# A change to a kernel

A Trainium2 kernel in raw Bass. Each change is traced through the code before it is run; then its result is given, and at the end why.

## The inputs

From the reference program:

~~~python
D_MODEL = 1024
BATCH = 1
SEQ = 256
DEPTH = 2
N_MIXERS = 2
GRID_W = 64
S5_WIDTH = D_MODEL // 2
S5_GROUP = 16
S5_STATE = 64
S5_GROUPS = S5_WIDTH // S5_GROUP
DT_MIN = 1e-3
DT_MAX = 1e-1
N_HEADS = 16
HEAD_DIM = D_MODEL // N_HEADS
WIN_ROWS_MAX = 8
WIN_COLS = 16
Q_COL_BLOCK = 16
COL_BAND = Q_COL_BLOCK + WIN_COLS
N_COL_BLOCKS = GRID_W // Q_COL_BLOCK
N_GROUPS = 4
EXPERTS_PER_GROUP = 8
TOP_K_IN_GROUP = 2
EXPERT_FF = D_MODEL // 4
PLE_DIM = 256
N_S5_LAYERS = (DEPTH + 1) // 2
N_NAT_LAYERS = DEPTH // 2
RMS_EPS = 1e-6
MASK_VALUE = -1e30
kernel_name = "hybrid_s5_natten_hmoe_encoder"
~~~

The reference program's inputs, by name, type and shape:

~~~text
x: float32 [1, 256, 1024]
p: float32 [2, 1, 256, 256]
norm_mix: float32 [2, 1024]
norm_ffn: float32 [2, 1024]
norm_ple: float32 [2, 1024]
s5_w_in: float32 [1, 1024, 512]
s5_lam_re: float32 [1, 2, 32, 64]
s5_lam_im: float32 [1, 2, 32, 64]
s5_log_dt: float32 [1, 2, 32]
s5_b_re: float32 [1, 2, 32, 64, 16]
s5_b_im: float32 [1, 2, 32, 64, 16]
s5_c_re: float32 [1, 2, 32, 16, 64]
s5_c_im: float32 [1, 2, 32, 16, 64]
s5_d: float32 [1, 512]
s5_w_out: float32 [1, 512, 2048]
nat_w_qkv: float32 [1, 1024, 3072]
nat_q_norm: float32 [1, 64]
nat_k_norm: float32 [1, 64]
nat_rpb: float32 [1, 16, 15, 31]
nat_w_o: float32 [1, 1024, 1024]
moe_w_group: float32 [2, 1024, 4]
moe_b_group: float32 [2, 4]
moe_w_expert: float32 [2, 1024, 32]
moe_b_expert: float32 [2, 32]
moe_w_gate: float32 [2, 4, 8, 1024, 256]
moe_w_up: float32 [2, 4, 8, 1024, 256]
moe_w_down: float32 [2, 4, 8, 256, 1024]
ple_w_proj: float32 [2, 256, 1024]
ple_w_gate: float32 [2, 1024, 1024]
~~~

## The kernel

This version passes the check below. Parts that the changes do not touch are left out, as marked.

~~~python
import math
from contextlib import ExitStack
import concourse.bass as bass
from concourse import mybir
F32 = mybir.dt.float32
F32R = mybir.dt.float32r
U32 = mybir.dt.uint32
I32 = mybir.dt.int32
ALU = mybir.AluOpType
ACT = mybir.ActivationFunctionType
AX = mybir.AxisListType
P = 128
D = 1024
T = 256
TT = T // P
KD = D // P
# ... lines 17 to 21 left out
NH, HD, GW, ROWS = 16, 64, 64, 4
NPR = NH // 2
# ... lines 24 to 30 left out
NE = NG * EG
# ... lines 32 to 45 left out
def program(nc, I, out):
    ctx = ExitStack()
    with ctx:
        sems = {}
        def S(name):
            if name not in sems:
                sems[name] = ctx.enter_context(nc.semaphore(name))
            return sems[name]
        base = 16512
        addr = [base]
        def at(name, shape, dtype, off):
            return nc.alloc_sbuf_tensor_at(name, shape, dtype, offset=off)
# ... lines 58 to 82 left out
        rstd = new("rstd", [P, 4])
# ... lines 84 to 91 left out
        x = at("x", [P, TT, D], F32, A0)
        A_H = A0 + 8192
        hhi = at("hhi", [P, TT, KD, P], F32R, A_H)
        hlo = at("hlo", [P, TT, KD, P], F32R, A_H + 8192)
        A_XG = A_H + 16384
        xg = at("xg", [P, KD, 2 * T], F32, A_XG)
        hf = at("hf", [P, TT, KD, P], F32, A_XG + 8192)
        hsq = at("hsq", [P, TT, D], F32, A_H)
        hT = at("hT", [P, KD, T], F32, A_XG)
        A_HI = A_XG + 32768
        A_O = A_HI + 32768
        ohi = at("ohi", [P, D], F32R, A_H)
        olo = at("olo", [P, D], F32R, A_H + 4096)
# ... lines 105 to 108 left out
        h = at("h", [P, TT, D], F32, A_O)
# ... lines 110 to 114 left out
        A_W = A_S + 2048 + 4096
# ... lines 116 to 118 left out
        A_R = A_W + 5632
        RS = 6144
        assert A_R + 4 * RS * 4 <= 229368
        ring = [at(f"ring{s}", [P, RS], F32, A_R + s * RS * 4) for s in range(4)]
        ring += [at(f"ring{4 + s}", [P, RS], F32, A_XG + 16384 + s * RS * 4) for s in range(2)]
        S_OV = 5
        PS = ctx.enter_context(nc.psum_tensor("PS", [P, 8, 512], F32))
        ubias = nc.dram_tensor("ubias", (NH, ROWS * UDC * ROWS), F32, kind="Internal").ap()
# ... lines 127 to 129 left out
        items = []
        def item(s, *parts):
            items.append((s, parts))
            return len(items) - 1
        IT = {}
        IT["w_in"] = item(0, (0, I["s5_w_in"][0].rearrange("(k p) n -> p k n", p=P)))
        wo_s5 = I["s5_w_out"][0].rearrange("(k p) n -> p k n", p=P)
        IT["w_out"] = [item(0, (0, wo_s5[:, :, 0:D])), item(1, (0, wo_s5[:, :, D:2 * D]))]
        moe_item = []
        def moe_items(i, order_):
            moe_item.append(len(items))
# ... lines 141 to 158 left out
        IT["qkv"] = [item((3 + n) % 4, (0, wq[:, :, 512 * n:512 * n + 512])) for n in range(6)]
# ... lines 160 to 164 left out
        for n, (s, _) in enumerate(items):
# ... lines 166 to 169 left out
        dense = [IT["ple"][0][0], IT["ple"][0][2]] + IT["qkv"] + [IT["ple"][1][0], IT["ple"][1][2]]
        done = {IT["w_in"]: ("s5_T", 3)}
        done.update({n: ("glu_done", 4) for n in IT["w_out"]})
        for i in range(2):
            done.update({moe_item[i] + e: ("d_done", 2 * (NP * i + e // 2) + 2) for e in range(NE)})
            done.update({n: ("split_done", 4 * dense.index(n if n in dense else IT["ple"][i][0]) + 4)
                         for n in IT["ple"][i]})
        done.update({n: ("split_done", 4 * dense.index(n) + 4) for n in IT["qkv"]})
        done.update({n: ("wo_done", c + 3) for c, n in enumerate(IT["wo"])})
# ... lines 179 to 182 left out
        for i in range(2):
            for e in range(NE):
                s_ = items[moe_item[i] + e][0]
                cnt_[s_] = cnt_.get(s_, 0) + 1
                nth_moe[moe_item[i] + e] = cnt_[s_]
        def arrived(eng, n):
            eng.wait_ge(loaded[items[n][0]], 80 * nth[n])
        def later_arrived(eng, n):
            eng.wait_ge(later[items[n][0]], 32 * nth_moe[n])
# ... lines 192 to 194 left out
        def down_arrived(eng, n):
            eng.wait_ge(down_loaded[items[n][0]], 16 * nth_moe[n])
# ... lines 197 to 203 left out
        NI = {0: 0, 2: 1, 3: 2, 5: 3}
        x_part = (S("glu_used"), S("wo_used"))
        O1 = A_R + RS * 4
        A_T = A_R + 2 * RS * 4
        s5W = at("s5W", [P, 2, SG, L, SH], F32, A_XG)
        s5V = at("s5V", [P, 2, SG, L, SH], F32, A_HI)
# ... lines 210 to 213 left out
        hsq0 = at("hsq0", [P, TT, D], F32, A_XG)
# ... lines 215 to 221 left out
        rpt = at("rpt", [NH, 2 * WR - 1, 2 * WC - 1], F32, A_S + 4096)
        ubt = at("ubt", [NH, ROWS, UDC, ROWS], F32, A_S)
        dec = at("dec", [P, SG, NC_], F32, O1 + 16384)
        craw = at("craw", [P, 2, 4, 2, SP_], F32, A_R + 16384)
        cT = at("cT", [P, 2, SG, SH], F32, A_R + 16384 + 4096)
# ... lines 227 to 241 left out
        sc = [at(f"sc{n}", [P, SG, NC_], F32, a_) for n, a_ in
              enumerate((A_R + 16384, A_R + 20480, A_O, A_O + 4096, A_H + 12288, O1 + 20480))]
        ys = at("ys", [P, L, 8, SH], F32, A_XG + 24576)
        yT = [at(f"yT{n}", [P, SW // P, T], F32, A_XG + 4096 * n) for n in range(5)]
        glu = [at(f"glu{n}", [P, 512], F32, A_XG + 20480 + 2048 * n) for n in range(2)]
        RX = A_W
        wr = at("wr", [P, KD, NE + NG], F32, A_W + 4096)
        rbias = at("rbias", [P, NE + NG], F32, A_W + 5248)
        lg = at("lg", [P, TT, 40], F32, RX)
        gmx = at("gmx", [P, TT, 8], F32, RX + 320)
        gix = at("gix", [P, TT, 8], U32, RX + 384)
        emx = at("emx", [P, TT, 8], F32, RX + 448)
        eix = at("eix", [P, TT, 8], U32, RX + 512)
        gf = at("gf", [P, TT], F32, RX + 576)
        eid = at("eid", [P, TT, 2], F32, RX + 608)
        gex = at("gex", [P, TT, NG], F32, RX + 640)
        gsum = at("gsum", [P, TT], F32, RX + 672)
        dlt = at("dlt", [P, TT], F32, RX + 704)
        e21 = at("e21", [P, TT], F32, RX + 736)
        wgt = at("wgt", [P, TT, 2], F32, RX + 768)
        ngm = at("ngm", [P, TT], F32, RX + 800)
        den = at("den", [P, TT], F32, RX + 832)
        most = at("most", [1, 8], F32, RX + 864)
        pen = at("pen", [P, TT, NE], F32, RX + 896)
        ml = at("ml", [P, TT, NE], F32, RX + 1152)
        eq = at("eq", [P, TT, 2, NE], F32, RX + 1408)
        low = at("low", [P, TT, 2, NE], F32, RX + 1920)
        ptmp = at("ptmp", [P, TT, 2, NE], F32, RX + 1920)
        mb = at("mb", [P, TT, 2, NE], F32R, RX + 2432)
        msk, below = mb[:, :, 0], mb[:, :, 1]
# ... lines 272 to 288 stand in the diff
        qkw8 = at("qkw8", [P, 1], F32, A_W + 1248)
        mx = at("mx", [P, 4, NB_], F32, A_W + 1056)
        rs = at("rs", [P, 4, NB_], F32, A_W + 1120)
        rr = at("rr", [P, 4, NB_], F32, A_W + 1184)
        rawh = [at(f"rawh{d}", [P, KD, T], F32R, A_O if d == 1 else A_XG) for d in range(3)]
        rawl = [at(f"rawl{d}", [P, KD, T], F32R, A_HI + 24576 if d == 1 else A_XG + 8192) for d in range(3)]
        xsq = at("xsq", [P, TT, D], F32, A_HI)
        dwh = at("dwh", [P, 4, 2, 512], F32R, A_XG + 16384)
        ringr = [at(f"ringr{s}", [P, KD, 512], F32R, A_R + s * RS * 4) for s in range(4)]
        x_whole = (S("x_added"), S("ple_used"), S("x_added"))
        x_base = (0, 0, 4)
        def norm_of(n):
            return 0 if n in IT["ple"][0] else 1 if n in IT["qkv"] else 2
        def dense_w(n, c):
            s = items[n][0]
            return (ring[s][:, 1024 * c:1024 * c + 1024].rearrange("p (k n) -> p k n", k=2),
                    ringr[s][:, 2 * c:2 * c + 2, :])
        pT = at("pT", [P, 2, T], F32, A_H + 12288)
        sg = [at(f"sg{n}", [P, 512], F32, A_H + 2048 + 2048 * n) for n in range(2)]
        pr = [at(f"pr{n}", [P, 512], F32, A_H + 6144 + 2048 * n) for n in range(2)]
        xo = at("xo", [P, KD, CAP], F32, A_O)
        selTo = at("selTo", [CAP, T], F32, A_H)
        oo = at("oo", [CAP, D], F32, A_H + 1024)
        slu = at("slu", [CAP, FF], F32, A_H + 5120)
# ... lines 313 to 345 left out
        def store(eng, n, rows):
            c, t = divmod(n, 2)
            cs = slice(512 * c, 512 * c + 512)
            eng.wait_ge(S("ple_used"), 4 + n + 1)
            for r in rows:
                eng.dma_start(by_rows(out[0], r)[:, t, cs], x[r::ROWS, t, cs]).then_inc(S("stored"), 16)
        @block.sync
        def _(sp):
            def load(n):
                s, parts = items[n]
# ... lines 356 to 358 left out
                for j, (c, src, *rows) in enumerate(parts):
# ... lines 360 to 362 left out
                    dst = ring[s][:, c:c + w] if not rows else ring[s][rows[0]::ROWS, c:c + w]
                    if len(src.shape) == 3:
                        dst = dst.rearrange("p (k n) -> p k n", k=src.shape[1])
                    sp.dma_start(dst, src).then_inc(loaded[s], 80 - 16 * (len(parts) - 1) if j == 0 else 16)
            def load_gate_up(n):
                s, (gate_, up_, down_) = items[n]
# ... lines 369 to 373 left out
            def load_pair(n):
                i, e = (0, n - moe_item[0]) if n < moe_item[1] else (1, n - moe_item[1])
                if not in_halves(n):
                    sp.wait_ge(S("gu_done"), NP * i + e // 2 - 2)
                    for m in (n, n + 1):
                        s, (gate_, up_, down_) = items[m]
# ... lines 380 to 382 left out
                for half in range(2):
                    sp.wait_ge(S("gu_done" if half else "gu_half"), NP * i + e // 2 - 2)
                    for m in (n, n + 1):
                        s, (gate_, up_, down_) = items[m]
                        cs = slice(1024 * half, 1024 * half + 1024)
                        sem = later[s] if half else loaded[s]
                        sp.dma_start(ring[s][:, 0:2048][:, cs], gate_[1][:, cs]).then_inc(sem, 16 if half else 64)
                        sp.dma_start(ring[s][:, 2048:4096][:, cs], up_[1][:, cs]).then_inc(sem, 16)
            def load_down(n, first):
                s, (gate_, up_, down_) = items[n]
                if not first:
                    name, value = done[prev[n]]
                    sp.wait_ge(S(name), value)
                sp.dma_start(ring[s][:, 4096:6144], down_[1]).then_inc(down_loaded[s], 16)
# ... lines 397 to 400 left out
            for c, nm in enumerate(("s5_b_re", "s5_b_im")):
# ... lines 402 to 408 left out
            for c, nm in enumerate(("s5_c_re", "s5_c_im")):
# ... lines 410 to 413 left out
                         allow_slow_non_contiguous=True).then_inc(S("d_loaded"), 16)
            sp.wait_ge(S("uT_part"), 4)
            sp.dma_start(ud.rearrange("(k p) t -> p k t", p=P),
                         uT[:, :, :, :].rearrange("p k s c -> p k (s c)")).then_inc(S("u_moved"), 16)
            sp.wait_ge(S("u_moved"), 16)
            uv = ud.rearrange("(g h) (s c) -> s h g c", h=SH, s=L)
            for s in range(L):
                sp.dma_start(us[SH * s:SH * s + SH, :, :], uv[s]).then_inc(S("u_moved"), 16)
            load_router(sp, 0)
            for i in range(2):
                sp.dma_start(gT[:, i, :], I["norm_ffn"][i].rearrange("(p k) -> p k", k=KD)).then_inc(S("gT_loaded"), 16)
            for d, v_ in enumerate((I["norm_ple"][0], I["norm_mix"][1], I["norm_ple"][1])):
                sp.dma_start(gT[:, 2 + d, :], v_.rearrange("(k p) -> p k", p=P),
                             allow_slow_non_contiguous=True).then_inc(S("gT_loaded"), 16)
            load(IT["w_out"][0])
            sp.wait_ge(S("dec_ready"), 2)
            sp.wait_ge(S("ctab_ready"), 1)
            sp.wait_ge(S("prod_ready"), 2)
            load(IT["w_out"][1])
            sp.wait_ge(S("y_done"), 2)
            for i in range(2):
                m0 = moe_item[i]
                for e in range(6):
                    if items[m0 + e][0] == 4:
# ... lines 438 to 446 stand in the diff
                    if p >= 4:
                        load_down(m0 + 2 * p - 2, False)
                        load_down(m0 + 2 * p - 1, False)
                wviews = [I["moe_w_gate"][i].rearrange("g j (p k) n -> p (g j) (k n)", k=KD),
                          I["moe_w_up"][i].rearrange("g j (p k) n -> p (g j) (k n)", k=KD),
                          I["moe_w_down"][i].rearrange("g j (p k) n -> p (g j) (k n)", k=2)]
                def more(n):
                    sp.wait_ge(S(f"ov_free{i}"), n + 1)
                    e = n % NE
                    for c, w in enumerate(wviews):
                        sp.dma_start(ring[S_OV][:, 2048 * c:2048 * c + 2048],
                                     w[:, bass.ds(e, 1), :].rearrange("p e n -> p (e n)"))\
                            .then_inc(S(f"ov_loaded{i}"), 16)
                for n in (IT["ple"][i][1], IT["ple"][i][0], IT["ple"][i][2]):
                    load(n)
                if i == 0:
                    load(IT["qkv"][0])
                sp.wait_ge(S("d_done"), 2 * NP * (i + 1))
                overflow(sp, i, more, lambda: sp.sem_inc(S(f"ov_free{i}"), 1),
                         lambda: sp.wait_ge(S(f"ov_free{i}"), NOV + 1))
                if i == 0:
                    for n in IT["qkv"][1:] + IT["wo"]:
                        load(n)
            for n in range(4):
# ... lines 471 to 473 left out
        def _(pool):
# ... lines 475 to 502 left out
            def norm_pow(n):
                pool.wait_ge(S("ms_ready"), NI[n] + 1)
                m = slice(2 * (NI[n] % 2), 2 * (NI[n] % 2) + TT)
                pool.tensor_tensor(rstd[:, m], ms[:, m], mhalf[:, 0:TT], ALU.pow).then_inc(S("rstd_ready"), 1)
# ... lines 507 to 547 left out
            for n in range(8):
                q, c = divmod(n % 4, 2)
                g0 = slice(16 * q, 16 * q + 16)
                dst = (s5W if n < 4 else s5V)[:, c, g0]
                minus = c == (0 if n < 4 else 1)
                pool.wait_ge(S("prod_ready"), n + 1)
                pool.tensor_tensor(dst, dst, tmp[n % 2][:, :, :, :], ALU.subtract if minus else ALU.add)\
# ... lines 555 to 584 left out
                    link(pool.affine_select(out=m, in_=m, compare_op=ALU.is_ge, fill=MASKV,
                                            base=base_ + 4 * sign * c0,
                                            pattern=[[0, j1 - j0], [4 * sign, c1 - c0], [0, ROWS]],
                                            channel_multiplier=-sign))
                keep(0, 1, 0, BC, 1, 4 * WC // 2 + 3)
                keep(0, 1, WC, BC, -1, 4 * (WC // 2 - 1))
                keep(1, 3, 0, BC, 1, 3)
                keep(1, 3, 0, BC, -1, 4 * (WC - 1))
                keep(3, 4, 0, WC, 1, 3 - 4 * WC // 2)
                keep(3, 4, 0, BC, -1, 4 * (WC + WC // 2 - 1))
            norm_pow(3)
            pool.wait_ge(S("x_ready"), 3)
            for j in range(NB_):
                for par in range(2):
                    for rq in range(ROWS):
                        off = par * ROWS * UDC * ROWS + rq * UDC * ROWS + ROWS * (QC * j - BAND[j])
                        src = bass.AP(ubias.tensor, off,
                                      [[ROWS, QC], [2 * ROWS * UDC * ROWS, NPR], [1, P]])
                        pool.dma_start(bias[64 * par + rq:64 * par + 64:ROWS, :, j, :], src)\
                            .then_inc(S("bias_loaded"), 16)
            pool.wait_ge(S("bias_loaded"), 16 * NB_ * 2 * ROWS)
            for a in range(NPR):
                pool.tensor_tensor(bias[:, a], bias[:, a], maskb[:, :, :, :].rearrange("p j c r -> p j (c r)")[:, :, ::-1],
                                   ALU.add).then_inc(S("bias_ready"), 1)
            for t in range(TT):
# ... lines 610 to 619 stand in the diff
        def _(ac):
            link = seq(ac, S("act_own"))
            def norm_sq():
                ac.wait_ge(S("x_loaded"), 16 * ROWS)
                for t in range(TT):
                    ac.activation(hsq0[:, t, :], x[:, t, :], ACT.Square, accum_out=ss[:, t:t + 1])\
                        .then_inc(S("ss_ready"), 1)
            def raw_sq(d):
                for t in range(TT):
                    ac.wait_ge(x_whole[d], x_base[d] + 3 + t)
                    m = 2 * ((d + 1) % 2) + t
                    ac.activation(xsq[:, t, :], x[:, t, :], ACT.Square, accum_out=ss[:, m:m + 1])\
                        .then_inc(S("ss_ready"), 1)
            def raw_hi(d, kq):
                for t in range(TT):
                    ac.wait_ge(S("raw_T"), 4 * d + 2 * kq + t + 1)
                    ac.activation(rawh[d][:, 4 * kq:4 * kq + 4, P * t:P * t + P],
                                  PS[:, NB + 2 * kq + t, :].rearrange("p (k t) -> p k t", k=4),
                                  ACT.Copy).then_inc(S("rawh_ready"), 1)
            def dense_hi(n, c0, c1):
                q = 4 * dense.index(n)
                if c0 == 0:
                    arrived(ac, n)
                for c in range(c0, c1):
                    if q + c >= 4:
                        ac.wait_ge(S("split_done"), q + c - 3)
                    g = GD[norm_of(n)]
                    for k in range(2):
                        ins = ac.activation(dwh[:, c, k], dense_w(n, c)[0][:, k], ACT.Copy,
                                            scale=gT[:, g, 2 * c + k:2 * c + k + 1])
                    ins.then_inc(S("dense_hi"), 1)
            def input_rows():
                ac.wait_ge(S("rstd_ready"), 1)
                for t in range(TT):
                    ac.activation(h[:, t, :], x[:, t, :], ACT.Copy, scale=rstd[:, t:t + 1]).then_inc(S("h_ready"), 1)
            def input_evict():
                ac.wait_ge(S("gain_loaded"), 16)
                for k in range(KD):
                    ac.wait_ge(S("h_T"), k // 2 + 1)
                    ac.activation(s5hT[:, k, :], PS[:, 4 + k // 2, T * (k % 2):T * (k % 2) + T], ACT.Copy,
                                  scale=gT[:, 5, k:k + 1]).then_inc(S("hT_a"), 1)
# ... lines 661 to 668 left out
            ac.activation(pw[:, 5], pw[:, 1], ACT.Sin, scale=TURN).then_inc(S("powx_ready"), 1)
            ac.activation(pw[:, 6], pw[:, 2], ACT.Sin, scale=TURN).then_inc(S("powx_ready"), 1)
            ac.activation(pq[:, 5], pq[:, 0], ACT.Exp).then_inc(S("trig_ready"), 1)
            ac.activation(pw[:, 3], pw[:, 0], ACT.Exp).then_inc(S("powx_ready"), 1)
            ac.activation(pw[:, 4], pw[:, 0], ACT.Exp, scale=-1.0).then_inc(S("powx_ready"), 1)
            link(ac.activation(t32[:, 2], pq[:, 0], ACT.Exp, scale=float(L)))
# ... lines 675 to 677 left out
            ac.activation(dec[:, :, :], bc(t32[:, 2], 2, NC_), ACT.Copy).then_inc(S("dec_ready"), 1)
            ac.wait_ge(S("cphase_ready"), 1)
            ac.wait_ge(S("s5_T"), 2)
            ac.activation(stab[:, :, :], sc[5][:, :, :], ACT.Sin, scale=TURN)
            link(ac.activation(ctab[:, :, :], sc[5][:, :, :], ACT.Abs))
            ac.activation(ctab[:, :, :], ctab[:, :, :], ACT.Sin, bias=quarter[:, 0:1], scale=-TURN)\
                .then_inc(S("ctab_ready"), 1)
            ac.wait_ge(S("s5_T"), 3)
            for k in range(4):
                ac.activation(uT[:, k].rearrange("p s (r c) -> p s r c", r=ROWS),
                              PS[:, 4 + k // 2, T * (k % 2):T * (k % 2) + T]
                              .rearrange("p (c s r) -> p s r c", s=L, r=ROWS), ACT.Copy).then_inc(S("uT_part"), 1)
            for c in range(2):
                ac.wait_ge(S("c_T"), c + 1)
                ac.activation(cT[:, c].rearrange("p (b j) h -> p j b h", j=4),
                              PS[:, 1, :].rearrange("p (j b h) -> p j b h", j=4, h=SH), ACT.Copy)\
                    .then_inc(S("cT_ready"), 1)
            def weights_T(n):
                ac.wait_ge(S("W_T"), n + 1)
                ac.activation(s5WT[:, 2 * n:2 * n + 2].rearrange("p g r n -> p (g r n)"), PS[:, 2 + n % 2, :], ACT.Copy)\
                    .then_inc(S("WT_ready"), 1)
            def inputs(m):
                ac.wait_ge(S("v_done"), m + 1)
                ac.activation(vS[:, 2 * m:2 * m + 2].rearrange("p b r n -> p (b r n)"), PS[:, V_BANK[m], :], ACT.Copy)\
# ... lines 702 to 710 left out
            for n in range(SG // 4):
                ac.wait_ge(S("T_done"), 2 * n + 2)
                ac.activation(s5T[1][:, 4 * n:4 * n + 4, :].rearrange("p g n -> p (g n)"),
                              PS[:, 2 * (n % 2) + 1, :], ACT.Copy).then_inc(S("T1_raw"), 1)
            def y_evict(k):
                ac.wait_ge(S("y_done"), k + 1)
                ac.activation(ys[:, :, 4 * k:4 * k + 4, :].rearrange("c s g h -> c g s h"),
                              PS[:, 6 + k, :].rearrange("c (g s h) -> c g s h", g=4, s=L),
                              ACT.Copy).then_inc(S("ys_part"), 1)
            def gelu_tanh(k):
                ac.wait_ge(S("inner_ready"), k + 1)
                ac.activation(yT[3][:, k, :], yT[2][:, k, :], ACT.Tanh, scale=math.sqrt(2 / math.pi))\
# ... lines 723 to 727 left out
            def square(i, t):
                ac.wait_ge(x_part[i], 2 * t + 2)
                ac.activation(hsq[:, t, :], x[:, t, :], ACT.Square, accum_out=fss[:, t:t + 1]).then_inc(S("fss_ready"), 1)
            def x_evict(i, t):
                ac.wait_ge(S("x_T"), 2 * (TT * i + t) + 1)
                ac.activation(hT[:, 0:4, P * t:P * t + P], PS[:, 2 * t, :].rearrange("p (k t) -> p k t", k=4),
                              ACT.Copy).then_inc(S("xT_a"), 1)
            def token_split(i, t):
                ac.wait_ge(S("frstd_ready"), TT * i + t + 1)
                link(ac.activation(hf[:, t], x[:, t, :].rearrange("p (a k) -> p k a", k=KD), ACT.Copy,
                                   scale=frstd[:, t:t + 1]))
                ac.activation(hhi[:, t], hf[:, t], ACT.Copy).then_inc(S("hhi_ready"), 1)
# ... lines 740 to 749 left out
            def gather_evict(i, k):
                ac.wait_ge(S("gather_done"), KD * i + k + 1)
                ac.activation(xg[:, k, :], PS[:, GBANK[k], :], ACT.Copy, scale=gT[:, i, k:k + 1])\
# ... lines 753 to 759 left out
            def out_hi(i, p):
                for n in range(2):
# ... lines 762 to 764 left out
                    ac.activation(ohi[:, 512 * n:512 * n + 512], PS[:, 2 + n, :], ACT.Copy)\
                        .then_inc(S("ohi_ready"), 1)
            def moe(i):
# ... lines 768 to 784 left out
                ac.activation(pT[:, :, :].rearrange("p k t -> p (k t)"), PS[:, 0, :], ACT.Copy).then_inc(S("pT_ready"), 1)
# ... lines 786 to 792 left out
            def ple(i):
                ga, pj, gb = IT["ple"][i]
                d = 2 * i
                dense_hi(ga, 0, 2)
                raw_hi(d, 0)
                raw_hi(d, 1)
                dense_hi(ga, 2, 4)
                raw_sq(d)
                dense_hi(gb, 0, 4)
                ac.wait_ge(S("rstd_ready"), NI[2 + 3 * i] + 1)
                def sigmoid(n):
                    k = 4 * i + n
                    if n == 2:
                        ac.wait_ge(S("first_done"), i + 1)
                    else:
                        ac.wait_ge(S("split_done"), 4 * dense.index(gb if n == 3 else ga) + 4)
                    if k >= 2:
                        ac.wait_ge(S("ple_used"), k - 1)
                    t = n % 2
                    ac.activation(sg[n % 2][:, :], PS[:, 4 + n, :], ACT.Sigmoid,
                                  scale=rstd[:, 2 + t:3 + t]).then_inc(S("sg_ready"), 1)
                sigmoid(0)
                sigmoid(1)
                sigmoid(2)
                if i == 0:
                    raw_hi(1, 0)
                    dense_hi(IT["qkv"][0], 0, 2)
                sigmoid(3)
                if i == 0:
                    raw_hi(1, 1)
                    dense_hi(IT["qkv"][0], 2, 4)
                    raw_sq(1)
            moe(0)
            ple(0)
            for c, nm in enumerate(("nat_q_norm", "nat_k_norm")):
                for d in range(2):
# ... lines 829 to 851 stand in the diff
                for n in range(2):
                    ac.wait_ge(S("q_T"), 2 * t + n + 1)
# ... lines 854 to 859 stand in the diff
                    for j in range(NB_):
                        ac.activation(prob[:, a % 4, j, :], prob[:, a % 4, j, :], ACT.Exp, bias=mx[:, a % 4, j:j + 1],
                                      accum_out=rs[:, a % 4, j:j + 1]).then_inc(S("exp_ready"), 1)
                if a >= 2:
                    b = a - 2
                    ac.wait_ge(S("prob_T"), b + 1)
                    if b >= 2:
                        ac.wait_ge(S("pv_done"), b - 1)
                    ac.activation(probT[:, b % 2].rearrange("p j q -> p (j q)"), PS[:, 2 + b % 2, :], ACT.Copy)\
                        .then_inc(S("probT_ready"), 1)
            square(1, 0)
            x_evict(1, 0)
            token_split(1, 0)
            moe(1)
            ple(1)
            store(ac, 3, (2, 3))
        @block.vector
        def _(ve):
            link = seq(ve, S("dve_own"))
            tt = ve.tensor_tensor
            ts = ve.tensor_scalar
            stt = ve.scalar_tensor_tensor
            def mean_raw(d):
                ve.wait_ge(S("ss_ready"), TT * (d + 2))
                m = slice(2 * ((d + 1) % 2), 2 * ((d + 1) % 2) + TT)
                ts(ms[:, m], ss[:, m], 1.0 / D, EPS, ALU.mult, ALU.add).then_inc(S("ms_ready"), 1)
# ... lines 886 to 892 left out
            def dense_lo(n, c0, c1):
                for c in range(c0, c1):
                    ve.wait_ge(S("dense_hi"), 4 * dense.index(n) + c + 1)
                    w, lo = dense_w(n, c)
                    g = GD[norm_of(n)]
                    for k in range(2):
                        ins = stt(lo[:, k], w[:, k], gT[:, g, 2 * c + k:2 * c + k + 1], dwh[:, c, k].bitcast(F32),
                                  ALU.mult, ALU.subtract)
                    ins.then_inc(S("dense_lo"), 1)
# ... lines 902 to 944 left out
            ts(ms[:, 0:TT], ss[:, 0:TT], 1.0 / D, EPS, ALU.mult, ALU.add).then_inc(S("ms_ready"), 1)
# ... lines 946 to 961 left out
            for n in range(8):
                q, c = divmod(n % 4, 2)
                gg = slice(16 * q, 16 * q + 16)
                if n < 4:
                    dst, f0, f1, w = s5W[:, c, gg], bbar[:, 0, gg], bbar[:, 1, gg], pwP[:, 0]
                else:
                    dst, f0, f1, w = s5V[:, c, gg], cT[:, 0, gg], cT[:, 1, gg], pwP[:, 1]
# ... lines 969 to 975 left out
                tt(dst, bc(f0, 2, L), bc(w[:, c, gg], 3, SH), ALU.mult)
# ... lines 977 to 1037 left out
            def mean_square(i, t):
                ve.wait_ge(S("fss_ready"), TT * i + t + 1)
                ts(fms[:, t:t + 1], fss[:, t:t + 1], 1.0 / D, EPS, ALU.mult, ALU.add).then_inc(S("fms_ready"), 1)
# ... lines 1041 to 1056 left out
            def route(i):
# ... lines 1058 to 1086 left out
                link(ve.tensor_reduce(slot[:, :, :].rearrange("p t j -> p (t j)"),
                                      ptmp[:, :, :, :].rearrange("p t j e -> p (t j) e"), AX.X, ALU.add))
# ... lines 1089 to 1095 left out
            def bounds_of(i):
# ... lines 1097 to 1099 left out
                link(ve.tensor_reduce(most[0:1, 0:1], tally[0:1, 0, :], AX.X, ALU.max))
                ts(many[:, :], most[0:1, 0:1], float(CAP), None, ALU.is_gt).then_inc(S("many_ready"), 1)
                link(ve.tensor_copy(tal[:, :, :], tally))
                for h_ in range(2):
                    b = slice(CAP * h_, CAP * h_ + CAP)
# ... lines 1105 to 1124 left out
            def rows_evict(i):
                for n, dst in enumerate((srow, wrow)):
                    ve.wait_ge(S("row_done"), 2 * i + n + 1)
                    ve.tensor_copy(dst[:, :], PS[:, 2 + n, :]).then_inc(S("row_ready"), 1)
# ... lines 1129 to 1150 left out
            def out_lo(i, p):
                for n in range(2):
                    ve.wait_ge(S("ohi_ready"), 2 * (NP * i + p) + n + 1)
                    cs = slice(512 * n, 512 * n + 512)
                    tt(olo[:, cs], PS[:, 2 + n, :], ohi[:, cs].bitcast(F32), ALU.subtract)\
# ... lines 1156 to 1229 left out
            def ple(i):
                ga, pj, gb = IT["ple"][i]
                d = 2 * i
                dense_lo(ga, 0, 1)
                raw_lo(d, 0)
                dense_lo(ga, 1, 2)
                raw_lo(d, 1)
                dense_lo(ga, 2, 4)
                mean_raw(d)
                dense_lo(gb, 0, 4)
# ... lines 1240 to 1243 left out
                    ve.wait_ge(S("sg_ready"), k + 1)
                    link(tt(sg[b][:, :], sg[b][:, :], PS[:, n, :], ALU.mult))
                    xs = x[:, t, 512 * c:512 * c + 512]
                    ins = tt(xs, xs, sg[b][:, :], ALU.add)
                    ins.then_inc(S("ple_used"), 1)
                gated(0)
                gated(1)
                gated(2)
                if i == 0:
                    raw_lo(1, 0)
                    dense_lo(IT["qkv"][0], 0, 2)
                gated(3)
                if i == 0:
                    raw_lo(1, 1)
                    dense_lo(IT["qkv"][0], 2, 4)
                    mean_raw(1)
                    ve.wait_ge(S("ple_used"), 4)
                    ve.sem_inc(S("x_ready"), 1)
            moe(0)
            ple(0)
            def qkv_evict(w):
                n = 2 * w + 1
                ve.wait_ge(S("split_done"), 4 * dense.index(IT["qkv"][w]) + 4)
                dst = qk[:, 1, 8 * w:8 * w + 8, :].rearrange("p a d -> p (a d)") if w < 4 else \
# ... lines 1268 to 1293 stand in the diff
                ve.wait_ge(S("s_done"), a + 1)
                if a >= 4:
                    ve.wait_ge(S("prob_T"), a - 3)
                tt(prob[:, b], PS[:, SB[a % 3], :].rearrange("p (j k) -> p j k", j=NB_), bias[:, a, :, ::-1], ALU.add)\
                    .then_inc(S("sb_ready"), 1)
                ve.wait_ge(S("sb_ready"), a + 1)
                ve.tensor_reduce(mx[:, b, :], prob[:, b], AX.X, ALU.max, negate=True).then_inc(S("mx_ready"), 1)
            def normalise(a):
                b = a % 4
                ve.wait_ge(S("exp_ready"), NB_ * (a + 1))
                link(ve.reciprocal(rr[:, b, :], rs[:, b, :]))
                tt(prob[:, b], prob[:, b], bc(rr[:, b, :], 2, P), ALU.mult).then_inc(S("prob_ready"), 1)
            def out_evict(a):
                ve.wait_ge(S("pv_done"), a + 1)
                ve.tensor_copy(oT[:, a, :], PS[:, 4 + a % 2, 0:T]).then_inc(S("oT_ready"), 1)
            for a in range(NPR + 4):
                if a < NPR:
                    scores(a)
                if 1 <= a <= NPR:
                    normalise(a - 1)
                if a >= 4:
                    out_evict(a - 4)
            for n in range(4):
                t, c = divmod(n, 2)
# ... lines 1318 to 1329 left out
        def _(pe):
# ... lines 1331 to 1348 left out
            def dense_unit(n, b0, c, k, t):
                d = norm_of(n)
                r = slice(P * t, P * t + P)
                lo, hi = dense_w(n, c)[1][:, k, :], dwh[:, c, k, :]
                for w, (a_, b_) in enumerate(((rawh[d], lo), (rawl[d], hi), (rawh[d], hi))):
# ... lines 1354 to 1356 left out
            def dense_mm(n, b0, c0, c1):
                q, d = 4 * dense.index(n), norm_of(n)
                for c in range(c0, c1):
                    pe.wait_ge(S("rawl_ready"), 4 * d + 2 * (c // 2) + 2)
                    pe.wait_ge(S("dense_lo"), q + c + 1)
                    for k in range(2):
                        for t in range(TT):
                            ins = dense_unit(n, b0, c, k, t)
                    ins.then_inc(S("split_done"), 1)
            def dense_rows(n, b0, t):
                q = 4 * dense.index(n)
                for c in range(4):
                    pe.wait_ge(S("dense_lo"), q + c + 1)
                    for k in range(2):
                        ins = dense_unit(n, b0, c, k, t)
                    if t:
                        ins.then_inc(S("split_done"), 1)
# ... lines 1374 to 1453 left out
            for n in range(SG // 4):
# ... lines 1455 to 1458 left out
                for gg in range(4):
                    for c in range(2):
                        for d in range(2):
                            hf = slice(64 * d, 64 * d + 64)
# ... lines 1463 to 1483 left out
            for w, n in enumerate((0, 4, 1, 5)):
# ... lines 1485 to 1489 left out
            for s in range(L):
                for j in range(4):
                    r = slice(NC_ * j, NC_ * j + NC_)
# ... lines 1493 to 1503 left out
            for n in range(4):
# ... lines 1505 to 1507 left out
                for w in range(2):
                    wv = ring[w][:, 0:4 * D].rearrange("p (k n) -> p k n", k=4)
# ... lines 1510 to 1527 left out
            def places(i):
                pe.wait_ge(S("msk_ready"), i + 1)
                dst = PS[:, 4, 0:TT * NE].rearrange("p (t e) -> p t e", t=TT)
                for t in range(TT):
                    mm(dst, ones[:, :], bc(mb[:, t, 1], 1, TT), start=t == 0, stop=False)
                mm(dst[:, 1], ones[:, :], mb[:, 0, 0], start=False, stop=False)
                mm(dst, tri[:, :], msk, start=False, stop=True).then_inc(S("pos_done"), 1)
# ... lines 1535 to 1542 left out
            def gather(i, k):
                if k >= 6:
                    pe.wait_ge(S("xg_ready"), KD * i + k - 5)
                for w, half in enumerate((hhi, hlo)):
# ... lines 1547 to 1556 left out
            def gate_up(i, p, k0, k1):
                n = NP * i + p
                wv = []
                for h_ in range(2):
# ... lines 1561 to 1565 left out
                    wv.append(ring[items[it][0]][:, 0:4096].rearrange("p (u k f) -> p k u f", u=2, k=KD))
# ... lines 1567 to 1586 left out
            def down(i, p, n):
                wd = []
                for h_ in range(2):
# ... lines 1590 to 1592 left out
                    wd.append(ring[items[it][0]][:, 4096:6144].rearrange("p (k n) -> p k n", k=2))
# ... lines 1594 to 1604 left out
            def combine(i, p):
                pe.wait_ge(S("selT_ready"), NP * i + p + 1)
                for n in range(2):
                    pe.wait_ge(S("olo_ready"), 2 * (NP * i + p) + n + 1)
                    for t in range(TT):
                        for w, o_half in enumerate((ohi, olo)):
# ... lines 1611 to 1614 left out
            def moe(i):
# ... lines 1616 to 1646 left out
                pv = ring[items[pj][0]][:, 2048:2560].rearrange("p (t n) -> p t n", t=TT)
# ... lines 1648 to 1682 left out
            def ple(i):
                ga, pj, gb = IT["ple"][i]
                sp_ = items[pj][0]
                wp_v = ring[sp_][:, 0:2048].rearrange("p (k n) -> p k n", k=2)
                def projection(n):
                    c, t = divmod(n, 2)
                    for k in range(2):
                        mm(PS[:, n, :], pT[:, k, P * t:P * t + P], wp_v[:, k, 512 * c:512 * c + 512],
                           start=k == 0, stop=k == 1)
                d = 2 * i
                pe.wait_ge(S("pT_ready"), i + 1)
                projection(0)
                projection(1)
                raw_T(d, 0)
                raw_T(d, 1)
                projection(2)
                projection(3)
                dense_mm(ga, 4, 0, 4)
                pe.wait_ge(S("rawl_ready"), 4 * d + 4)
                dense_rows(gb, 6, 0)
                if i == 0:
                    raw_T(1, 0)
                dense_rows(gb, 6, 1)
            moe(0)
            ple(0)
# ... lines 1708 to 1719 stand in the diff
                        if t:
                            pe.wait_ge(S("qT_ready") if b == 4 else S("kT_ready"), n + 1)
                        for a in range(4):
                            hd = (0 if b == 4 else NH) + 2 * (4 * n + a)
# ... lines 1724 to 1733 stand in the diff
                for j in range(NB_):
                    for par in range(2):
                        r = slice(64 * par, 64 * par + 64)
                        ins = mm(PS[r, SB[a % 3], P * j:P * j + P], qT[r, a, 64 * j:64 * j + 64],
                                 kT[r, a, ROWS * BAND[j]:ROWS * BAND[j] + P], start=True, stop=True)
# ... lines 1739 to 1752 stand in the diff
                for j, (v_, n) in enumerate(V_OF):
                    for par in range(2):
                        r = slice(64 * par, 64 * par + 64)
                        ins = mm(PS[r, 4 + a % 2, 64 * j:64 * j + 64],
                                 v_[:, n, HD * (2 * a + par):HD * (2 * a + par) + HD],
                                 probT[:, a % 2, j, r], start=True, stop=True)
                ins.then_inc(S("pv_done"), 1)
            for a in range(NPR + 3):
                if a < NPR:
                    scores(a)
                if 2 <= a < NPR + 2:
                    prob_T(a - 2)
                if a >= 3:
                    values(a - 3)
            pe.wait_ge(S("oT_ready"), NH // 2)
            for n in range(4):
                t, c = divmod(n, 2)
                if t == 0:
                    arrived(pe, IT["wo"][c])
                if n >= 2:
                    pe.wait_ge(S("wo_used"), n - 1)
                wv = ring[items[IT["wo"][c]][0]][:, 0:4096].rearrange("p (k n) -> p k n", k=KD)
                for k in range(KD):
                    ins = mm(PS[:, 6 + n % 2, :], oT[:, k, P * t:P * t + P], wv[:, k, :], start=k == 0, stop=k == KD - 1)
                ins.then_inc(S("wo_done"), 1)
# ... lines 1778 to 1785 left out
def kernel(**inputs):
# ... lines 1787 to 1795 left out
    out = nc.dram_tensor("out_0", (1, T, D), F32, kind="ExternalOutput").ap()
# ... lines 1797 to 1799 left out
~~~

## The check

Each version is built for the chip and then run in the instruction-level simulator with its race detector on. The run must end, and the outputs must be finite and agree with the reference within bounds. A version can fail by a data race, a semaphore race, a deadlock, NaN or inf, wrong values, a read of memory that it has not written, or a refusal by the build. The simulator fills memory that was never written with NaN and refuses most reads of bytes that still belong to an earlier tile.

## Change 1, to the kernel above

~~~diff
--- before.py
+++ after.py
@@ -272,17 +272,17 @@
         okr = at("okr", [P, 2, NP], F32, RX + 2944)
         qk = at("qk", [P, TT, 2 * NH, HD], F32, A_HI)
         vt = at("vt", [P, TT, D], F32, A_HI + 16384)
-        sq = at("sq", [P, 2 * NH, HD], F32, A_XG)
+        sq = at("sq", [P, TT, 2 * NH, HD], F32, A_XG)
         qss = at("qss", [P, TT, 2 * NH], F32, A_W)
         qms = at("qms", [P, TT, 2 * NH], F32, A_W + 256)
         qrs = at("qrs", [P, TT, 2 * NH], F32, A_W + 512)
         qkw = at("qkw", [P, 2], F32, A_W + 1024)
-        qT = at("qT", [P, NH // 2, T], F32, A_XG + 16384)
-        kT = at("kT", [P, NH // 2, T], F32, A_XG + 24576)
+        qT = at("qT", [P, NH // 2, T], F32, A_R + 1 * RS * 4 + 16384)
+        kT = at("kT", [P, NH // 2, T], F32, A_R + 2 * RS * 4 + 16384)
         oT = at("oT", [P, NH // 2, T], F32, A_O)
         bias = at("bias", [P, NPR, NB_, P], F32, A_H)
         maskb = at("maskb", [P, NB_, BC, ROWS], F32, A_S)
-        vb = at("vb", [P, 2, D], F32, A_HI + 24576)
+        vb = at("vb", [P, 2, D], F32, A_R + 16384)
         V_OF = ((vt, 0), (vb, 0), (vb, 1), (vt, 1))
         prob = at("prob", [P, 4, NB_, P], F32, A_XG)
         probT = at("probT", [P, 2, NB_, P], F32, A_XG + 8192)
@@ -438,9 +438,14 @@
                         if i == 0:
                             sp.wait_ge(S("x_ready"), 1)
                         else:
-                            sp.wait_ge(S("pv_done"), NPR)
+                            sp.wait_ge(S("k_T"), 2 * TT)
+                            sp.wait_ge(S("split_done"), 4 * dense.index(IT["qkv"][5]) + 4)
+                    if i == 1 and items[m0 + e][0] == 5:
+                        sp.wait_ge(S("pv_done"), NPR)
+                        load_down(m0 + 1, True)
                     load_gate_up(m0 + e)
-                    load_down(m0 + e, True)
+                    if i == 0 or e != 1:
+                        load_down(m0 + e, True)
                 for p in range(3, NP + 1):
                     if p < NP:
                         load_pair(m0 + 2 * p)
@@ -610,10 +615,12 @@
                 pool.wait_ge(S("qms_ready"), t + 1)
                 pool.tensor_tensor(qrs[:, t, :], qms[:, t, :], mhalf[:, :], ALU.pow)\
                     .then_inc(S("qrs_ready"), 1)
-            pool.wait_ge(S("qkv_a"), 6)
-            pool.wait_ge(S("qkv_d"), 6)
-            for n, (p0, p1, t, src0) in enumerate(((0, 96, 0, 32), (96, P, 1, 0), (0, 32, 0, 96), (32, P, 1, 0))):
-                pool.dma_start(vb[p0:p1, n // 2, :], vt[src0:src0 + p1 - p0, t, :]).then_inc(S("v_moved"), 16)
+            for c in range(2):
+                pool.wait_ge(S("qkv_a"), 5 + c)
+                pool.wait_ge(S("qkv_d"), 5 + c)
+                cs = slice(512 * c, 512 * c + 512)
+                for n, (p0, p1, t, src0) in enumerate(((0, 96, 0, 32), (96, P, 1, 0), (0, 32, 0, 96), (32, P, 1, 0))):
+                    pool.dma_start(vb[p0:p1, n // 2, cs], vt[src0:src0 + p1 - p0, t, cs]).then_inc(S("v_moved_later" if c else "v_moved"), 16)
             moe(1)
             norm_pow(5)
         @block.scalar
@@ -829,23 +836,20 @@
                     ac.dma_start(qkw[64 * d:64 * d + 64, c:c + 1], I[nm][0].rearrange("(p a) -> p a", a=1))\
                         .then_inc(S("qkw_loaded"), 16)
             load_router(ac, 1)
-            for w in range(7):
-                if 0 < w < 6:
-                    dense_hi(IT["qkv"][w], 0, 4)
-                if w:
-                    v_ = w - 1
-                    ac.wait_ge(S("split_done"), 4 * dense.index(IT["qkv"][v_]) + 4)
-                    dst = qk[:, 0, 8 * v_:8 * v_ + 8, :].rearrange("p a d -> p (a d)") if v_ < 4 else \
-                        vt[:, 0, 512 * (v_ - 4):512 * (v_ - 4) + 512]
-                    ac.wait_ge(S("rstd_ready"), NI[3] + 1)
-                    ac.activation(dst, PS[:, 2 * (v_ % 2), :], ACT.Copy, scale=rstd[:, 0:1]).then_inc(S("qkv_a"), 1)
-                if w == 5:
+            def qkv_evict(v_):
+                ac.wait_ge(S("split_done"), 4 * dense.index(IT["qkv"][v_]) + 4)
+                dst = qk[:, 0, 8 * v_:8 * v_ + 8, :].rearrange("p a d -> p (a d)") if v_ < 4 else \
+                    vt[:, 0, 512 * (v_ - 4):512 * (v_ - 4) + 512]
+                ac.wait_ge(S("rstd_ready"), NI[3] + 1)
+                ac.activation(dst, PS[:, 2 * (v_ % 2), :], ACT.Copy, scale=rstd[:, 0:1]).then_inc(S("qkv_a"), 1)
+            for w in range(1, 6):
+                dense_hi(IT["qkv"][w], 0, 4)
+                qkv_evict(w - 1)
+                if w == 4:
+                    ac.wait_ge(S("qkv_d"), 4)
+                    ac.wait_ge(S("qkv_a"), 4)
                     for t in range(TT):
-                        ac.wait_ge(S("qkv_d"), 4)
-                        ac.wait_ge(S("qkv_a"), 4)
-                        if t:
-                            ac.wait_ge(S("qss_ready"), t)
-                        ac.activation(sq[:, :, :], qk[:, t], ACT.Square).then_inc(S("sq_ready"), 1)
+                        ac.activation(sq[:, t], qk[:, t], ACT.Square).then_inc(S("sq_ready"), 1)
             ac.wait_ge(S("qkw_loaded"), 64)
             link(ac.activation(qkw8[:, :], qkw[:, 0:1], ACT.Copy, scale=1 / math.sqrt(HD)))
             for t in range(TT):
@@ -854,6 +858,7 @@
                     ac.activation(qT[:, 4 * n:4 * n + 4, P * t:P * t + P],
                                   PS[:, 4 + n, :].rearrange("p (a t) -> p a t", a=4), ACT.Copy,
                                   scale=qkw8[:, 0:1]).then_inc(S("qT_ready"), 1)
+            qkv_evict(5)
             for a in range(NPR + 2):
                 if a < NPR:
                     ac.wait_ge(S("mx_ready"), a + 1)
@@ -1268,26 +1273,26 @@
                     vt[:, 1, 512 * (w - 4):512 * (w - 4) + 512]
                 ve.wait_ge(S("rstd_ready"), NI[3] + 1)
                 ts(dst, PS[:, n % 4, :], rstd[:, 1:2], None, ALU.mult).then_inc(S("qkv_d"), 1)
-            for w in range(6):
-                if w:
-                    dense_lo(IT["qkv"][w], 0, 4)
-                if w:
-                    qkv_evict(w - 1)
+            for w in range(1, 5):
+                dense_lo(IT["qkv"][w], 0, 4)
+                qkv_evict(w - 1)
             for t in range(TT):
                 ve.wait_ge(S("sq_ready"), t + 1)
-                ve.tensor_reduce(qss[:, t, :], sq[:, :, :], AX.X, ALU.add).then_inc(S("qss_ready"), 1)
+                ve.tensor_reduce(qss[:, t, :], sq[:, t], AX.X, ALU.add).then_inc(S("qss_ready"), 1)
                 ve.wait_ge(S("qss_ready"), t + 1)
                 ts(qms[:, t, :], qss[:, t, :], 1.0 / HD, EPS, ALU.mult, ALU.add).then_inc(S("qms_ready"), 1)
-            qkv_evict(5)
+            dense_lo(IT["qkv"][5], 0, 4)
             for t in range(TT):
                 ve.wait_ge(S("qrs_ready"), t + 1)
                 tt(qk[:, t], qk[:, t], bc(qrs[:, t, :], 2, HD), ALU.mult).then_inc(S("qkn_ready"), 1)
+            qkv_evict(4)
             ve.wait_ge(S("qkw_loaded"), 64)
             for t in range(TT):
                 for n in range(2):
                     ve.wait_ge(S("k_T"), 2 * t + n + 1)
                     ts(kT[:, 4 * n:4 * n + 4, P * t:P * t + P], PS[:, 6 + n, :].rearrange("p (a t) -> p a t", a=4),
                        qkw[:, 1:2], None, ALU.mult).then_inc(S("kT_ready"), 1)
+            qkv_evict(5)
             def scores(a):
                 b = a % 4
                 ve.wait_ge(S("bias_ready"), a + 1)
@@ -1708,12 +1713,7 @@
             dense_mm(IT["qkv"][0], 0, 0, 1)
             raw_T(1, 1)
             dense_mm(IT["qkv"][0], 0, 1, 4)
-            for w in range(1, 6):
-                if w >= 2:
-                    pe.wait_ge(S("qkv_a"), w - 1)
-                    pe.wait_ge(S("qkv_d"), w - 1)
-                dense_mm(IT["qkv"][w], 2 * (w % 2), 0, 4)
-            for t in range(TT):
+            def qk_T(t):
                 pe.wait_ge(S("qkn_ready"), t + 1)
                 for b, what in ((4, "q_T"), (6, "k_T")):
                     for n in range(2):
@@ -1724,10 +1724,21 @@
                             ins = pe.transpose(PS[:, b + n, P * a:P * a + P],
                                                qk[:, t, hd:hd + 2, :].rearrange("p a d -> p (a d)"), ident[:, :])
                         ins.then_inc(S(what), 1)
+            for w in range(1, 6):
+                if w >= 2:
+                    pe.wait_ge(S("qkv_a"), w - 1)
+                    pe.wait_ge(S("qkv_d"), w - 1)
+                if w < 5:
+                    dense_mm(IT["qkv"][w], 2 * (w % 2), 0, 4)
+            dense_mm(IT["qkv"][5], 2, 0, 2)
+            qk_T(0)
+            dense_mm(IT["qkv"][5], 2, 2, 3)
+            qk_T(1)
+            dense_mm(IT["qkv"][5], 2, 3, 4)
             pe.wait_ge(S("qT_ready"), 4)
             pe.wait_ge(S("kT_ready"), 4)
-            pe.wait_ge(S("qkv_a"), 6)
-            pe.wait_ge(S("qkv_d"), 6)
+            pe.wait_ge(S("qkv_a"), 5)
+            pe.wait_ge(S("qkv_d"), 5)
             def scores(a):
                 if a >= 3:
                     pe.wait_ge(S("sb_ready"), a - 2)
@@ -1739,14 +1750,17 @@
                 ins.then_inc(S("s_done"), 1)
             def prob_T(a):
                 pe.wait_ge(S("prob_ready"), a + 1)
+                if a == 0:
+                    pe.wait_ge(S("qkv_a"), 6)
+                    pe.wait_ge(S("qkv_d"), 6)
                 if a >= 2:
                     pe.wait_ge(S("probT_ready"), a - 1)
                 for j in range(NB_):
                     ins = pe.transpose(PS[:, 2 + a % 2, P * j:P * j + P], prob[:, a % 4, j, :], ident[:, :])
                 ins.then_inc(S("prob_T"), 1)
             def values(a):
-                if a == 0:
-                    pe.wait_ge(S("v_moved"), 64)
+                if a % 4 == 0:
+                    pe.wait_ge(S("v_moved_later" if a else "v_moved"), 64)
                 pe.wait_ge(S("probT_ready"), a + 1)
                 if a >= 2:
                     pe.wait_ge(S("oT_ready"), a - 1)
~~~

### Trace

1. The diff, hunk by hunk.
- Buffers: `sq` gains a TT dimension (8192 to 16384 bytes at A_XG). `qT`, `kT` and `vb` move to A_R+RS*4+16384, A_R+2*RS*4+16384 and A_R+16384.
- SP: the ring-4 wait for layer 1 becomes `k_T` 4 plus `split_done` of qkv[5]. `pv_done` moves to ring 5. The down load of item 1 is deferred.
- Pool: `vb` moves in two column halves on `v_moved` and a new `v_moved_later`.
- ACT: eviction becomes a function, both squares run without a `qss_ready` wait, and evict 5 goes after the `qT` copies.
- DVE: reduces come before `dense_lo` of qkv[5], evict 4 after the normalisation, evict 5 after `kT`.
- PE: `qk_T` is interleaved with the chunks of qkv[5] (banks 2,3 against 4–7). The wait before scores drops to 5, `prob_T(0)` waits for 6, and `values` waits at a=0 and a=4.

2. Bytes of the moved buffers. RS is 6144 floats, 24576 bytes. Each tail starts at 16384 and runs 8192 bytes, so `vb`, `qT`, `kT` exactly fill columns 4096:6144 of rings 0, 1 and 2. `ringr` is [P,8,512], 16384 bytes, so the low halves stop before the tails. The qkv items use `(3 + n) % 4`: rings 3,0,1,2,3,0, with 8*512 = 4096 columns each. The `wo` views are `[:, 0:4096]`. The only printed users of the tails in this phase are expert down matrices `[:, 4096:6144]`. Layer 0's were consumed before its `d_done`, and the new writers run behind the qkv matmuls that follow on PE.

3. Can a layer-1 down load overwrite a tail still in use? `load_down(m0 + e, True)` has no wait of its own, so SP order decides. Items on rings 1 and 2 follow `wo` there: their `load_gate_up` predecessor condition is `("wo_done", c + 3)`, and `wo` matmuls follow all `values` on PE. For ring 0 the predecessor is qkv[5], whose `split_done` comes before attention, so `vb` would be exposed. The diff skips the down load of e=1 and issues it after `pv_done` 8. That fits ring 3 for e=0 (free after qkv[4], no tail tenant) and ring 0 for e=1. The ring order is in lines left out; nothing printed contradicts it. The deferred load still increments `down_loaded` once, so the count 16*nth holds.

4. Ring 4 spans A_XG+16384 to A_HI+8192: `dwh` (16384 bytes) and then `qk` for t=0. `qT` and `kT` have left that area. Does anything still read it? `split_done` of qkv[5] covers the last reads of `dwh` by PE, and DVE's reads precede them through `dense_lo`. `k_T` reaches 2 per t, so 4 at the end; PE matmuls complete in program order by the Trainium skill's TensorE page, so the `q_T` transposes are finished too. ACT squares and DVE scaling of `qk` precede `qkn_ready`. Closed. Ring 5 starts at A_HI+8192 (`qk` t=1, `vt`), guarded by `pv_done` 8, and the vt-to-vb DMAs are waited for in `values`.

5. `sq` now covers A_XG to A_XG+16384, ending where `dwh` starts. It overlaps `rawh[0]`/`rawl[0]`, last read by PE in ple(0); the squares wait `qkv_a` 4, whose evictions follow later `split_done` values. `prob` and `probT` reuse the bytes: DVE writes `prob` after its own reduces waited on `sq_ready` and after later semaphore round trips, and ACT writes `probT` only downstream of those. With separate slots the removed `qss_ready` wait protects nothing.

6. Deadlock walk. ACT w=4: `dense_hi(4)`, evict 3, then `qkv_d` 4, which DVE reaches with its loop w=1..4 (evicts 0..3). Both squares follow. ACT w=5: `dense_hi(5)` waits for chunk c of qkv[4], whose `dense_lo` DVE has already issued; then evict 4. DVE reduces, runs `dense_lo(5)`, waits for `qrs_ready` from Pool, normalises `qk`, evicts 4, then waits for `k_T`. PE at w=5 waits for 4 and 4, runs two chunks of qkv[5], then `qk_T(0)`. ACT and DVE are then at the `qT`/`kT` copies for t=0, neither having to reach evict 5 first. PE runs chunk 2, then `qk_T(1)`, waiting `qT_ready`/`kT_ready` n+1 = 1 and 2, which t=0 supplies. Chunk 3 then releases evict 5 on both. PE waits for 4, 4, 5, 5: all reachable. No cycle appears.

7. Pool's order: bias work, the `qrs` loop, then the moves. Bias needs `x_ready` 3 and nothing from attention. The moves wait 5, then 6, which need nothing from Pool after `qrs`. No cycle.

8. PSUM banks. qkv[5] is w=5: 2*(5%2)=2, banks 2 and 3. DVE evicts n=11, bank 3; ACT bank 2. qkv[3] used the same banks, and `qkv_a`/`qkv_d` 4 covers those reads. qkv[4] is in banks 0 and 1, covered by 5 before scores. Could scores land in 2 or 3 before evict 5? The `SB` list is left out, but in the steady state `prob_T` holds 2,3 and pv holds 4,5, while scores only wait on `sb_ready`; `SB` therefore fits 0,1,6,7, covered by `qkv` 5 and `kT_ready` 4. `prob_T(0)` writes bank 2 after waiting for 6. The transposes interleaved into the open qkv[5] group write banks 4–7; the Trainium skill's PSUM page limits the clearing of written-bits to the bank addressed, so the partial sums in 2,3 survive.

9. Values. Column half c of `vt` comes from qkv[4+c], so count 5+c suffices for each set of moves. Heads for a=0..3 end at 64*7+64 = 512; a=4..7 use 512:1024. `values(0)` waits `v_moved` 64 (four DMAs at 16), `values(4)` waits `v_moved_later` 64; each total is reached only when all four finish. Direct reads of `vt` for a>=4 follow `prob_T(0)`, which waited for 6. The four pieces fill 0:96, 96:128, 0:32, 32:128 of the two slots, so every byte of `vb` is written before being read.

10. Forecast. The riskiest new access is the down load into ring 0 over `vb`, closed by `sp.wait_ge(S("pv_done"), NPR)` ahead of `load_down(m0 + 1, True)`; its residual doubt is the ring order that is not printed. Every other count traced meets its producer, so a pass is expected.

Verdict before the run: it passes the check (chance of passing: 85 in 100).

### Result

The version passed the check. It also gave the right result on a Trainium2 chip.

## Why change 1 passed

A near version failed with a semaphore race:

~~~text
SemaphoreRace: PE (I-6602) waits for semaphore $178 v_moved >= 64, which can be met by Pool (I-1456) (incremented it to 16), Pool (I-1457) (incremented it to 32), Pool (I-1458) (incremented it to 48), Pool (I-1459) (incremented it to 64) and also by Pool (I-1462) (incremented it to 80), Pool (I-1463) (incremented it to 96), Pool (I-1464) (incremented it to 112), Pool (I-1465) (incremented it to 128): on hardware the wait may pass after either.
~~~

From that version to this one:

~~~diff
--- before.py
+++ after.py
@@ -621,5 +621,5 @@
                 cs = slice(512 * c, 512 * c + 512)
                 for n, (p0, p1, t, src0) in enumerate(((0, 96, 0, 32), (96, P, 1, 0), (0, 32, 0, 96), (32, P, 1, 0))):
-                    pool.dma_start(vb[p0:p1, n // 2, cs], vt[src0:src0 + p1 - p0, t, cs]).then_inc(S("v_moved"), 16)
+                    pool.dma_start(vb[p0:p1, n // 2, cs], vt[src0:src0 + p1 - p0, t, cs]).then_inc(S("v_moved_later" if c else "v_moved"), 16)
             moe(1)
             norm_pow(5)
@@ -1761,5 +1761,5 @@
             def values(a):
                 if a % 4 == 0:
-                    pe.wait_ge(S("v_moved"), 64 if a == 0 else 128)
+                    pe.wait_ge(S("v_moved_later" if a else "v_moved"), 64)
                 pe.wait_ge(S("probT_ready"), a + 1)
                 if a >= 2:
~~~

The place most easily broken is the move of `vt` into `vb`, now done in two column halves so that `values(0)` can start before the second half lands. Each half is four Pool DMAs of 16, so 64 in all. The line that keeps it right is `.then_inc(S("v_moved_later" if c else "v_moved"), 16)`: only the c=0 DMAs raise `v_moved`, and its only printed wait is for 64, their whole total. `values(4)` waits for 64 on `v_moved_later`.

The near version put all eight on `v_moved` and waited for 64, then 128. Its message shows the wait for 64 with two sets of increments that can meet it: I-1456 to I-1459 (16 to 64) and I-1462 to I-1465 (80 to 128). Nothing orders the second set after the first has completed or after PE's wait for 64: `qkv_a` and `qkv_d` at 6 order only their sources. The Trainium skill's DMA page states the rule: DMAs in flight on one semaphore can fill each other's count, since each DMA's engines finish independently, so 64 need not mean that the first half has landed. PE could then read unlanded rows of `vb` for head pairs a=0 to 3.

The other moved waits (5 before scores, 6 before `prob_T(0)`, `pv_done` before the deferred down load) also hold in the run.

The trace in hindsight. The forecast was right. Step 9 decided it: "four DMAs at 16" against each wait of 64, one semaphore per half, and columns 0:512 for a=0..3. It did not say why one shared semaphore would fail, and step 10 named the ring 0 down load as the riskiest access instead. Step 3 rested on the ring order in lines left out, and step 8 guessed `SB` from its fit; the simulator pass settles that neither produced a reported fault there. Step 2 speaks only of printed users of the tails.

To carry over. When one batch of DMAs is split so that a consumer may start after the first part, check that the later part raises a different semaphore, or is ordered after the first part's increments or after the consumer's wait for them.
